# A change to a kernel

A Trainium2 kernel in raw Bass. Each change is traced through the code before it is run; then its result is given, and at the end why.

## The inputs

From the reference program:

~~~python
D_MODEL = 2048
BATCH = 1
SEQ = 256
DEPTH = 1
DEC_BATCH = 1
DEC_SEQ = 64
PAST_LEN = 512
CHUNK = 64
D_MIX = D_MODEL
GM_WIDTH = D_MIX // 2
GM_HEADS = 8
GM_HEAD_DIM = GM_WIDTH // GM_HEADS
GM_CHUNK = 128
M_WIDTH = D_MIX - GM_WIDTH
M_HEAD_DIM = 64
M_HEADS = M_WIDTH // M_HEAD_DIM
M_GROUPS = 4
M_STATE = 128
M_CONV = 4
CONV_DIM = M_WIDTH + 2 * M_GROUPS * M_STATE
SSD_CHUNK = CHUNK
IN_DIM = 2 * GM_WIDTH + M_WIDTH + CONV_DIM + M_HEADS
SPLITS = (GM_WIDTH, 2 * GM_WIDTH, 2 * GM_WIDTH + M_WIDTH, 2 * GM_WIDTH + M_WIDTH + CONV_DIM)
N_EGROUPS = 4
EXPERTS_PER_GROUP = 4
N_EXPERTS = N_EGROUPS * EXPERTS_PER_GROUP
TOP_K_INNER = 2
D_EXPERT = 512
N_MOD = 6
EPS = 1e-6
kernel_name = "hymba_gmlp_ssd_hmoe_stream_step"
~~~

The reference program's inputs, by name, type and shape:

~~~text
x_prompt: float32 [1, 256, 2048]
x_sample: float32 [1, 64, 2048]
state_ssm: float32 [1, 1, 16, 64, 128]
state_conv: float32 [1, 1, 3, 2048]
c_prompt: float32 [1, 2048]
c_sample: float32 [1, 2048]
norm1_g: float32 [1, 2048]
norm2_g: float32 [1, 2048]
w_ada: float32 [1, 2048, 12288]
b_ada: float32 [1, 12288]
w_in: float32 [1, 2048, 5136]
gm_ln_g: float32 [1, 1024]
gm_ln_b: float32 [1, 1024]
gm_w_s: float32 [1, 8, 128, 128]
gm_b_s: float32 [1, 8, 128]
conv_w: float32 [1, 4, 2048]
conv_b: float32 [1, 2048]
dt_bias: float32 [1, 16]
a_log: float32 [1, 16]
d_skip: float32 [1, 16]
mnorm_g: float32 [1, 1024]
w_out: float32 [1, 2048, 2048]
w_router_group: float32 [1, 2048, 4]
b_router_group: float32 [1, 4]
w_router_expert: float32 [1, 2048, 16]
b_router_expert: float32 [1, 16]
w_gate: float32 [1, 16, 2048, 512]
w_up: float32 [1, 16, 2048, 512]
w_down: float32 [1, 16, 512, 2048]
final_norm_g: float32 [2048]
~~~

## The kernel

This version passes the check below. Parts that the changes do not touch are left out, as marked.

~~~python
from contextlib import ExitStack
import concourse.bass as bass
from concourse import mybir
from concourse.alu_op_type import AluOpType as ALU
F32 = mybir.dt.float32
I32 = mybir.dt.int32
U32 = mybir.dt.uint32
ACT = mybir.ActivationFunctionType
AX = mybir.AxisListType
P = 128
D = 2048
KT = D // P
SEQ, DEC = 256, 64
TOK = SEQ + DEC
NT = [128, 128, 64]
OFF = [0, 128, 256]
STREAM = [0, 0, 1]
# ... lines 18 to 25 left out
N = 512
HALF = N // 2
FE = 512
NE = 16
# ... lines 30 to 36 stand in the diff
        self.i = self.per = self.base = None
    def loop(self, i, per):
        self.i, self.per, self.base = i, per, self.n
    def end(self, rounds):
        assert self.n == self.base + self.per, (self.n - self.base)
        self.n = self.base + self.per * rounds
        self.i = None
# ... lines 44 to 47 left out
def trunk(nc, x_prompt, x_sample, state_ssm, state_conv, c_prompt, c_sample, norm1_g, norm2_g, w_ada, b_ada,
# ... lines 49 to 52 left out
    with ctx:
        def sem(name):
            return ctx.enter_context(nc.semaphore(name))
        TOTAL = 53200
        arena = ctx.enter_context(nc.sbuf_tensor("arena", [P, TOTAL], F32))
        ptr = [0]
        def at(off, *dims):
            size = 1
            for d in dims:
                size *= d
            assert off + size <= TOTAL
            v = arena[:, off:off + size]
            if len(dims) == 2:
                v = v.rearrange("p (a b) -> p a b", a=dims[0])
            if len(dims) == 3:
                v = v.rearrange("p (a b c) -> p a b c", a=dims[0], b=dims[1])
            return v
        def take(*dims):
            size = 1
            for d in dims:
                size *= d
            off = ptr[0]
            ptr[0] += size
            return at(off, *dims)
        SLOT = 4096
        W0, W1, A0, A1, E0, E1 = range(6)
        ptr[0] = 4 * SLOT
        ident, upper, after, before, ones, iota = (take(P) for _ in range(6))
        cT = take(KT, 32)
        craw = take(2, KT)
        modrow = take(2, N)
        wdt = take(KT, HEADS)
        wr = take(KT, 20)
# ... lines 86 to 90 left out
        bada = take(6, KT)
        gn = take(2, KT)
        modp = take(2, 2, KT)
        modq = take(4, 2, KT)
# ... lines 95 to 98 left out
        st = take(96)
# ... lines 100 to 105 left out
        SA = R1 + 6144
# ... lines 107 to 111 left out
        MX = SA + 4608
        mixT = at(MX, 16, TOK)
        csto = at(MX, D)
        HT = MX + 5120
        hT = at(HT, KT, TOK)
# ... lines 117 to 127 left out
        WT = at(TE + 4096, 8, P)
        END = TE + 5120
# ... lines 130 to 138 stand in the diff
        slot_off = [0, SLOT, 2 * SLOT, 3 * SLOT, EB, EB + SLOT]
        slots_ada = [at(o, 2, D) for o in slot_off]
        slots_w = [at(o, 8, N) for o in slot_off]
        yrow = at(0, 6, D)
        Xe, XeT, Ye = at(HT, D), at(HT + 2048, KT, P), at(HT + 4096, D)
# ... lines 144 to 147 left out
        top1, top2, mask, gsel, prod = (take(3, NE) for _ in range(5))
        pay = take(3, COLS, 4)
        lg = take(3, 20)
# ... lines 151 to 163 stand in the diff
        slot_in = [sem(f"slot{k}_in") for k in range(6)]
        slot_used = [sem(f"slot{k}_used") for k in range(6)]
        x_in = [sem(f"x{j}_in") for j in range(3)]
        cond_in, rows_in, gmraw_in, straw_in, small_in = map(sem, ("cond_in", "rows_in", "gmraw_in", "straw_in", "small_in"))
        consts, pe_consts, cT_clear, cT_ready = map(sem, ("consts", "pe_consts", "cT_clear", "cT_ready"))
# ... lines 169 to 175 stand in the diff
        sa_x, sa_s, xs_out, scm_out, xdt_ready = map(sem, ("sa_x", "sa_s", "xs_out", "scm_out", "xdt_ready"))
        ta_ready, seg, e_out, m_ready, ydiag, yoff, y_read = map(
            sem, ("ta_ready", "seg", "e_out", "m_ready", "ydiag", "yoff", "y_read"))
# ... lines 179 to 181 left out
        lng_in, v_out, v_cen, v_sq, v_var, v_std, vn_ready, gmv_stored = map(
            sem, ("lng_in", "v_out", "v_cen", "v_sq", "v_var", "v_std", "vn_ready", "gmv_stored"))
# ... lines 184 to 192 stand in the diff
            sem, ("Pm_ready", "info", "idx_ready", "Xe_in", "XTp", "XeT_v", "XeT_s"))
        sil_out, hid_ready, HTp, hidT_ready, Ye_v, Ye_s, iout_ready, scattered, routed = map(
# ... lines 195 to 203 stand in the diff
                 2: ["sa0"], 3: ["sb0"], 4: ["sc0"], 5: ["sd0"], 7: ["se0"], 8: ["sf0", "sa1"],
                 9: ["sb1"], 10: ["sc1"], 11: ["sd1"], 12: ["se1"], 13: ["sf1", "sa2"],
                 14: ["sb2"], 15: ["sc2"], 16: ["sd2"], 17: ["se2"], 18: ["sf2", "mf", "ln"], 19: ["so"],
# ... lines 207 to 212 stand in the diff
        def _(sp):
# ... lines 214 to 216 left out
            def ada(slot, m, k):
                sp.dma_start(slots_ada[slot], w_ada_v[:, 2 * k:2 * k + 2, bass.ds(m * D, D)]).then_inc(slot_in[slot], 16)
# ... lines 219 to 270 left out
            sp.wait_ge(gmv_stored, 16)
            def expert(e, i):
# ... lines 273 to 278 stand in the diff
                    else:
                        w = w_gate if kind == "g" else w_up
                        src = w[0, bass.ds(e, 1)].rearrange("e (p t) n -> p (e t) n", t=KT)[:, 8 * half:8 * half + 8, :]
                        dst = slots_w[s]
# ... lines 283 to 287 left out
            passes = sp.value_load(nit[0:1, 0:1].bitcast(I32), min_val=1, max_val=PASSES)
# ... lines 289 to 293 left out
            ye_rows = ye_d.rearrange("(r h) (k n) -> r h k n", h=2, k=2)
            for j in range(3):
                for c in range(2):
# ... lines 297 to 303 stand in the diff
                sp.wait_ge(out_ready, j + 1)
                sp.dma_start(dst, x1[0:n, j, :]).then_inc(stored, 16)
            sp.wait_ge(stored, 48)
        @block.gpsimd
        def _(pool):
# ... lines 309 to 332 left out
            pool.dma_start(wdt, w_in[0].rearrange("(p t) n -> p t n", t=KT)[:, :, DT0:DT0 + HEADS]).then_inc(small_in, 16)
            pool.dma_start(wrg, w_router_group[0].rearrange("(p t) n -> p t n", t=KT)).then_inc(small_in, 16)
# ... lines 335 to 342 stand in the diff
                    pool.wait_ge(xin_out, 8 * i + (k + 2))
                    pool.tensor_copy(cst[:, bass.ds(c, 1), 0:3], xin[:, bass.ds(c, 1), SEQ:SEQ + 3])
                    pool.tensor_copy(cst[:, bass.ds(c, 1), 3:6], xin[:, bass.ds(c, 1), CW - 3:CW]).then_inc(raw_saved, 1)
# ... lines 346 to 353 stand in the diff
            pool.dma_start(lng[:, 0, :], gm_ln_g[0].partition_broadcast(P)).then_inc(lng_in, 16)
# ... lines 355 to 368 left out
            pool.wait_ge(slot_used[W1], 14)
            pool.wait_ge(gm_ready, 6)
# ... lines 371 to 419 stand in the diff
                act.activation(cT[:, :, b], craw[:, b, :], ACT.Silu).then_inc(cT_ready, 1)
            for j in range(3):
# ... lines 422 to 426 left out
                    act.wait_ge(ssq, j)
# ... lines 428 to 451 stand in the diff
                    if c == 0:
# ... lines 453 to 541 left out
            for n in range(4, 10):
                for quarter in range(4):
                    if quarter == 3:
# ... lines 545 to 565 stand in the diff
                    act.activation(h2T[:, 4 * q:4 * q + 4, OFF[j]:OFF[j] + NT[j]],
                                   PB[k % 4][:, :].rearrange("p (c l) -> p c l", c=4)[:, :, 0:NT[j]], ACT.Copy).then_inc(h2T_s, 1)
            act.wait_ge(gexp_in, 1)
            act.activation(gw, gw, ACT.Exp).then_inc(gexp, 1)
# ... lines 570 to 586 stand in the diff
                    i = NE * p + e
                    act.wait_ge(slot_used[E1], i + 1)
# ... lines 589 to 601 left out
        def _(pe):
            mm, tr = nc.tensor.matmul, nc.tensor.transpose
            def arrived(slot, uses):
                pe.wait_ge(slot_in[slot], 16 * uses)
            def ada(slot, t0):
                for t in (t0, t0 + 1):
                    for j in range(4):
                        last = mm(PB[7][32 * j:32 * j + 32, :], lhsT=cT[:, t, :], rhs=slots_ada[slot][:, t - t0, j * N:j * N + N],
                                  start=(t == 0), stop=(t == KT - 1))
                last.then_inc(slot_used[slot], 1)
            def tiles(banks, xT_, t, w, start, stop):
                for j in range(2):
                    mm(banks[j][:, :], lhsT=xT_[:, t, OFF[j]:OFF[j] + P], rhs=w, start=start, stop=stop)
                for k in range(2):
                    last = mm(banks[2][DEC * k:DEC * k + DEC, 0:HALF], lhsT=xT_[:, t, SEQ:TOK], rhs=w[:, HALF * k:HALF * k + HALF],
# ... lines 617 to 627 stand in the diff
                    if t == 0:
                        pe.wait_ge(xn, j + 1)
                    if t >= 4 and j == 0:
                        pe.wait_ge((hT_v, hT_s)[t % 2], (t - 4) // 2 + 1)
# ... lines 632 to 637 stand in the diff
            tr(PB[0][:, P:P + 16], rows16[0:16, :], ident[0:16, 0:16]).then_inc(rowsT, 1)
# ... lines 639 to 645 left out
            pe.wait_ge(hT_s, 7)
            for c in range(8):
# ... lines 648 to 654 stand in the diff
                for c in range(2):
                    pe.wait_ge(xin_out, 8 * i + (4 * c + 1))
                    if c == 0:
# ... lines 658 to 663 stand in the diff
                                          start=(half == 0 and t == 0), stop=(half == 1 and t == 7))
                        last.then_inc(slot_used[slot], 1)
# ... lines 666 to 817 left out
            with pe.Fori(0, 2) as i:
                for c, (sa, sb, na, nb) in enumerate(((A0, A1, 21, 21), (W0, W1, 15, 15))):
                    pe.wait_ge(outp_read, 6 * i + (3 * c + 1))
                    for half, slot, uses in ((0, sa, na), (1, sb, nb)):
                        arrived(slot, i + uses)
                        if half == 1 or c == 1:
                            pe.wait_ge(gT_out, 6)
# ... lines 825 to 850 stand in the diff
                    mm(PB[6][:, 16 * j:16 * j + 16], lhsT=before if k == j else ones, rhs=mask[:, k, :], start=(k == 0), stop=(k == j))
# ... lines 852 to 859 stand in the diff
                    last = mm(PB[7][:, 0:4], lhsT=Pm[:, j, :], rhs=pay[:, j, bass.ds(e, 1), :] if not isinstance(e, int) else pay[:, j, e, :],
                              start=(j == 0), stop=(j == 2))
                last.then_inc(info, 1)
# ... lines 863 to 869 left out
            def expert(i, few):
# ... lines 871 to 886 left out
# ... lines 887 to 892 stand in the diff
                for slot, t0 in ((W0, 0), (W1, 2)):
                    arrived(slot, i + 17)
                    for t in range(t0, t0 + 2):
                        for c in range(4):
# ... lines 897 to 901 left out
                            else:
                                last = mm(PB[2 + c // 2 + 2 * (c % 2)][:, :], lhsT=hidT[:, P * t:P * t + P], rhs=w,
                                          start=(t == 0), stop=(t == 3))
# ... lines 905 to 914 stand in the diff
# ... lines 915 to 920 left out
        def _(dve):
            V = nc.vector
            step = Steps(dve, dve_step)
            def col(k, n=1, r=P):
                return st[0:r, k:k + n]
# ... lines 926 to 945 left out
            for k in range(2):
                dve.wait_ge(gmT, k + 1)
                V.tensor_tensor(WT[:, 4 * k:4 * k + 4, :], PB[1 + k][:, :].rearrange("p (h t) -> p h t", h=4),
                                upper.unsqueeze(1).to_broadcast([P, 4, P]), ALU.mult).then_inc(gm_out_v, 1)
            dve.wait_ge(xT, 16)
# ... lines 951 to 967 stand in the diff
                    t = bass.ds(8 * i + k, 1)
# ... lines 969 to 1116 left out
            for n in range(4, 10):
                for quarter in range(4):
# ... lines 1119 to 1131 stand in the diff
                        n = NT[j]
                        cols = bass.ds(1024 * i + N * c, N)
# ... lines 1134 to 1136 left out
                        else:
                            for h in range(2):
                                q = slice(DEC * h, DEC * h + DEC)
                                last = V.tensor_tensor(tmp[0:n, HALF * h:HALF * h + HALF], PB[4 * c + j][q, 0:HALF],
# ... lines 1141 to 1186 stand in the diff
# ... lines 1187 to 1220 left out
            def c16(a):
                return a.to_broadcast([P, 3, NE])
# ... lines 1223 to 1252 stand in the diff
                V.scalar_tensor_tensor(slotno, fold, small[:, one(i)], iota, ALU.mult, ALU.add).then_inc(slotno_ready, 1)
                dve.wait_ge(slotno_ready, i + 1)
                for j in range(3):
                    last = V.tensor_scalar(Pm[:, j, :], slotno, rk[:, j, one(i)], None, ALU.is_equal)
# ... lines 1257 to 1298 stand in the diff
                V.tensor_tensor(x1[0:n, j, :], x1[0:n, j, :], r0, ALU.add).then_inc(xf_ready, 1)
# ... lines 1300 to 1328 left out
~~~

## The check

Each version is built for the chip and then run in the instruction-level simulator with its race detector on. The run must end, and the outputs must be finite and agree with the reference within bounds. A version can fail by a data race, a semaphore race, a deadlock, NaN or inf, wrong values, a read of memory that it has not written, or a refusal by the build. The simulator fills memory that was never written with NaN and refuses most reads of bytes that still belong to an earlier tile.

## Change 1, to the kernel above

~~~diff
--- before.py
+++ after.py
@@ -30,7 +30,7 @@
 EPS = 1e-6
 OOB = 4096
 PASSES = 3
-COLS = PASSES * NE + 2
+COLS = PASSES * NE + 3
 class Steps:
     def __init__(self, eng, sem):
         self.eng, self.sem, self.n = eng, sem, 0
@@ -130,9 +130,10 @@
         stout = at(SA, 16, P)
         x1 = at(R1, 3, D)
         g1b = at(SA, 2, D)
-        h2p = at(SA, 2, D)
+        sq4 = at(SA + 4096, N)
         h2T = mixT
         s2b, a2b = at(HT, 2, D), at(HT + 4096, 2, D)
+        h2p = [at(SA, D), at(SA + 2048, D), at(SLOT, D)]
         tmp = modrow[:, 0, :]
         EB = VB
         assert EB + 2 * SLOT == END
@@ -151,13 +152,13 @@
         gw, goh, eoh1, eoh2, ein, eq, w4 = (take(3, 4) for _ in range(7))
         rt = take(3, 8)
         rk = take(3, COLS)
-        gtab, itab, iin, iout, nit, tokm = take(COLS), take(COLS), take(1), take(2), take(2), take(3)
+        gtab, itab, iin, iout, nit, tokm = take(COLS), take(COLS), take(1), take(1), take(2), take(3)
         small, small_pe = take(COLS), take(COLS)
-        in_add, out_add, half_add = take(COLS), take(COLS), take(COLS)
+        out_mul, out_add = take(COLS), take(COLS)
         hi, fold = take(1), take(P)
         assert ptr[0] <= MX, ptr[0]
         PB = [ctx.enter_context(nc.psum_tensor(f"bank{i}", [P, N], F32)) for i in range(8)]
-        mod_d = nc.dram_tensor("mod_rows", (6, 2, D), F32).ap()
+        mod_d = nc.dram_tensor("mod_rows", (4, 2, D), F32).ap()
         modf_d = nc.dram_tensor("mod_final", (4, 2, D), F32).ap()
         h2_d = nc.dram_tensor("h2_rows", (TOK, D), F32).ap()
         ye_d = nc.dram_tensor("expert_rows", (4 * TOK, D // 2), F32).ap()
@@ -169,7 +170,8 @@
         ssq, var, std, xn = map(sem, ("ssq", "var", "std", "xn"))
         xT, hT_v, hT_s = map(sem, ("xT", "hT_v", "hT_s"))
         rowsT, rows_out, gmT, gm_out_v, stTp, st_out = map(sem, ("rowsT", "rows_out", "gmT", "gm_out_v", "stTp", "st_out"))
-        modrow_out, mod_stored, modp_in, h1_ready = map(sem, ("modrow_out", "mod_stored", "modp_in", "h1_ready"))
+        modrow_out, mod_stored, modT, mod_ready, h1_v, h1_s = map(
+            sem, ("modrow_out", "mod_stored", "modT", "mod_ready", "h1_v", "h1_s"))
         xin_out, raw_saved, conv_acc, conv_silu, pads = map(sem, ("xin_out", "raw_saved", "conv_acc", "conv_silu", "pads"))
         dtp, dt_read, adt_ready, cum, cum_out, spe = map(sem, ("dtp", "dt_read", "adt_ready", "cum", "cum_out", "spe"))
         cs_t, cs_out, cs_stored = map(sem, ("cs_t", "cs_out", "cs_stored"))
@@ -184,9 +186,10 @@
         mixp, mix_read, u_out, gm_ready, gT, gT_out = map(sem, ("mixp", "mix_read", "u_out", "gm_ready", "gT", "gT_out"))
         modq_in, modf_ready, modf_stored, g1_in, s2_in, xr_in = map(
             sem, ("modq_in", "modf_ready", "modf_stored", "g1_in", "s2_in", "xr_in"))
-        outp_read, x1_ready, ssq2, var2, std2, h2_ready, h2_stored = map(
-            sem, ("outp_read", "x1_ready", "ssq2", "var2", "std2", "h2_ready", "h2_stored"))
-        h2Tp, h2T_v, h2T_s, lgp, lg_read = map(sem, ("h2Tp", "h2T_v", "h2T_s", "lgp", "lg_read"))
+        outp_read, x1_ready, ssq2, var2, std2, rstd2, h2_ready, h2_sample, tab_clear = map(
+            sem, ("outp_read", "x1_ready", "ssq2", "var2", "std2", "rstd2", "h2_ready", "h2_sample", "tab_clear"))
+        h2_stored = [sem(f"h2_stored{j}") for j in range(3)]
+        h2Tp, h2T_v, h2T_s, lgp = map(sem, ("h2Tp", "h2T_v", "h2T_s", "lgp"))
         gexp, gexp_in, mask_ready, rankp, tables, xf_ready = map(
             sem, ("gexp", "gexp_in", "mask_ready", "rankp", "tables", "xf_ready"))
         Pm_ready, info, idx_ready, Xe_in, XTp, XeT_v, XeT_s = map(
@@ -195,9 +198,8 @@
             sem, ("sil_out", "hid_ready", "HTp", "hidT_ready", "Ye_v", "Ye_s", "iout_ready", "scattered", "routed"))
         tail_in, fsq, fvar, fstd, out_ready, stored = map(
             sem, ("tail_in", "fsq", "fvar", "fstd", "out_ready", "stored"))
-        yrow_in = [sem(f"yrow{j}_in") for j in range(3)]
-        a_ready, dt_abs, Xe_clear, gather_due, scatter_due, Ye_free = map(
-            sem, ("a_ready", "dt_abs", "Xe_clear", "gather_due", "scatter_due", "Ye_free"))
+        a_ready, dt_abs, Xe_clear, indirect_due, Ye_free = map(
+            sem, ("a_ready", "dt_abs", "Xe_clear", "indirect_due", "Ye_free"))
         dve_step, pool_step, iota_int, slotno_ready = map(sem, ("dve_step", "pool_step", "iota_int", "slotno_ready"))
         block = ctx.enter_context(nc.Block())
         HOOKS = {0: ["cs"], 1: ["cum"],
@@ -207,6 +209,8 @@
                  20: ["gm0"], 21: ["gm1"], 22: ["gm2"], 23: ["gu0"]}
         def pos(c):
             return 4 * (3 - c // 4) + c % 4
+        def by_t(a, out=False):
+            return a.rearrange("q (t p) -> q p t" if out else "q (p t) -> q p t", t=KT)
         def col_of(n):
             return XBC0 + 3 * N - N * n
         @block.sync
@@ -273,6 +277,9 @@
                 for s, kind, half in order:
                     if not isinstance(i, int) or before_moe[s]:
                         sp.wait_ge(slot_used[s], i + before_moe[s])
+                    if isinstance(i, int) and s == W1:
+                        sp.wait_ge(h2_stored[2], 16)
+                        sp.wait_ge(h2Tp, 12)
                     if kind == "d":
                         src = w_down[0, bass.ds(e, 1)].rearrange("e (t p) n -> p (e t) n", p=P)[:, 2 * half:2 * half + 2, :]
                         dst = slots_ada[s]
@@ -297,7 +304,7 @@
                     r = c * TOK + OFF[j]
                     for h in range(2):
                         sp.dma_start(yrow[0:NT[j], 2 * j + c, :].rearrange("q (k h n) -> q h k n", k=2, h=2)[:, h],
-                                     ye_rows[r:r + NT[j], h]).then_inc(yrow_in[j], 16)
+                                     ye_rows[r:r + NT[j], h]).then_inc(x_in[j], 16)
             for j in range(3):
                 n = NT[j]
                 dst = y_prompt[0, OFF[j]:OFF[j] + n, :] if j < 2 else y_sample[0]
@@ -335,8 +342,6 @@
             pool.dma_start(wre, w_router_expert[0].rearrange("(p t) n -> p t n", t=KT)).then_inc(small_in, 16)
             pool.dma_start(br[:, 0:4], b_router_group[0].partition_broadcast(P)).then_inc(small_in, 16)
             pool.dma_start(br[:, 4:20], b_router_expert[0].partition_broadcast(P)).then_inc(small_in, 16)
-            pool.wait_ge(mod_stored, 64)
-            pool.dma_start(modp, mod_d[0:2].rearrange("m b (p t) -> p m b t", t=KT)).then_inc(modp_in, 16)
             with pool.Fori(0, 2) as i:
                 for k in range(8):
                     c = 8 * i + k
@@ -346,8 +351,8 @@
             pool.wait_ge(cs_out, 4)
             pool.dma_start(conv_prompt[0, 0], csto[0:3, :]).then_inc(cs_stored, 16)
             pool.dma_start(conv_sample[0, 0], csto[3:6, :]).then_inc(cs_stored, 16)
-            pool.wait_ge(mod_stored, 192)
-            pool.dma_start(modq, mod_d[2:6].rearrange("m b (p t) -> p m b t", t=KT)).then_inc(modq_in, 16)
+            pool.wait_ge(mod_stored, 128)
+            pool.dma_start(modq, mod_d.rearrange("m b (p t) -> p m b t", t=KT)).then_inc(modq_in, 16)
             pool.wait_ge(modf_ready, 1)
             pool.dma_start(modf_d.rearrange("m b (p t) -> p m b t", t=KT), modq).then_inc(modf_stored, 16)
             pool.wait_ge(ydiag, 12)
@@ -371,49 +376,77 @@
             for b in range(2):
                 pool.dma_start(s2b[:, b, :], modf_d[1, b].partition_broadcast(P)).then_inc(s2_in, 16)
                 pool.dma_start(a2b[:, b, :], modf_d[2, b].partition_broadcast(P)).then_inc(s2_in, 16)
-            for j in range(3):
-                pool.wait_ge(h2_ready, j + 1)
-                pool.dma_start(h2_d[OFF[j]:OFF[j] + NT[j], :], h2p[0:NT[j], j % 2, :]).then_inc(h2_stored, 16)
-            pool.wait_ge(h2_stored, 48)
+            pool.wait_ge(s2_in, 64)
+            pool.wait_ge(h2_sample, 1)
+            o = by_t(h2p[2][0:DEC], out=True)
+            pool.tensor_tensor(o, o, by_t(a2b[0:DEC, 1, :]), ALU.mult).then_inc(h2_sample, 1)
+            pool.wait_ge(h2_sample, 2)
+            pool.tensor_tensor(o, o, by_t(s2b[0:DEC, 1, :]), ALU.add).then_inc(h2_sample, 1)
+            pool.wait_ge(h2_sample, 3)
+            pool.dma_start(h2_d[SEQ:TOK, :], h2p[2][0:DEC]).then_inc(h2_stored[2], 16)
+            pool.wait_ge(h2_stored[1], 16)
+            pool.wait_ge(h2Tp, 8)
+            pool.memset(arena[:, SA + 2048:MX], 0.0).then_inc(tab_clear, 1)
+            pool.wait_ge(h2_ready, 2)
+            pool.memset(Xe, 0.0).then_inc(Xe_clear, 1)
+            last_row, last_result, last_half = pool.to_reg(TOK - 1), pool.to_reg(2 * TOK - 1), pool.to_reg(4 * TOK - 1)
+            def few_of(i):
+                return pool.value_load(small_pe[0:1, slice(i, i + 1) if isinstance(i, int) else bass.ds(i, 1)].bitcast(I32), min_val=0, max_val=1)
+            def gather(i):
+                few = few_of(i)
+                def rows(n):
+                    pool.sem_inc(indirect_due, 1)
+                    pool.indirect_dma_start(out=Xe[0:n], out_offset=None, in_=h2_d,
+                                            in_offset=bass.IndirectOffsetOnAxis(ap=iin[0:n].bitcast(U32), axis=0),
+                                            bounds_check=last_row, oob_is_err=False).then_inc(Xe_in, 16)
+                with pool.If(few > 0):
+                    rows(64)
+                with pool.Else():
+                    rows(P)
+            def scatter(i):
+                few = few_of(i)
+                def rows(dst, src, last):
+                    pool.sem_inc(indirect_due, 1)
+                    pool.indirect_dma_start(out=dst, out_offset=bass.IndirectOffsetOnAxis(ap=iout.bitcast(U32), axis=0),
+                                            in_=src, in_offset=None, bounds_check=last, oob_is_err=False).then_inc(scattered, 16)
+                with pool.If(few > 0):
+                    rows(ye_d, Ye[:, 0:1024], last_half)
+                with pool.Else():
+                    rows(ye_d.rearrange("(r h) n -> r (h n)", h=2), Ye, last_result)
+            pool.wait_ge(Xe_clear, 1)
+            for k in range(3):
+                pool.wait_ge(h2_stored[k], 16)
+            pool.wait_ge(idx_ready, 1)
+            gather(0)
+            pool.sem_inc(Ye_free, 1)
             pool.wait_ge(tables, 1)
             passes = pool.value_load(nit[0:1, 0:1].bitcast(I32), min_val=1, max_val=PASSES)
-            last_row, last_half = pool.to_reg(TOK - 1), pool.to_reg(4 * TOK - 1)
-            def gather():
-                pool.sem_inc(gather_due, 1)
-                pool.indirect_dma_start(out=Xe, out_offset=None, in_=h2_d,
-                                        in_offset=bass.IndirectOffsetOnAxis(ap=iin.bitcast(U32), axis=0),
-                                        bounds_check=last_row, oob_is_err=False).then_inc(Xe_in, 16)
-            pool.wait_ge(Xe_clear, 1)
-            pool.wait_ge(idx_ready, 1)
-            gather()
-            pool.sem_inc(Ye_free, 1)
+            pool.wait_ge(idx_ready, 2)
+            pool.wait_ge(XTp, 4)
+            gather(1)
             with pool.Fori(0, passes) as p:
                 with pool.Fori(0, NE) as e:
                     i = NE * p + e
-                    pool.wait_ge(idx_ready, i + 2)
-                    pool.wait_ge(XTp, 4 * i + 4)
-                    gather()
+                    pool.wait_ge(idx_ready, i + 3)
+                    pool.wait_ge(XTp, 4 * i + 8)
+                    gather(i + 2)
                     pool.wait_ge(iout_ready, i + 1)
                     pool.wait_ge(Ye_v, 2 * i + 3)
                     pool.wait_ge(Ye_s, 2 * i + 3)
-                    pool.sem_inc(scatter_due, 1)
-                    for h in range(2):
-                        pool.indirect_dma_start(out=ye_d, out_offset=bass.IndirectOffsetOnAxis(ap=iout[:, h:h + 1].bitcast(U32), axis=0),
-                                                in_=Ye[:, 1024 * h:1024 * h + 1024], in_offset=None, bounds_check=last_half,
-                                                oob_is_err=False).then_inc(scattered, 16)
-                    pool.wait_ge(scattered, 32 * i + 32)
+                    scatter(i)
+                    pool.wait_ge(scattered, 16 * i + 16)
                     pool.sem_inc(Ye_free, 1)
-            pool.wait_ge(Xe_in, 16 * NE * passes + 16)
+            pool.wait_ge(Xe_in, 16 * NE * passes + 32)
             pool.sem_inc(routed, 1)
             pool.wait_ge(cs_stored, 32)
         @block.scalar
         def _(act):
             act.sem_inc(modrow_out, 1)
             act.sem_inc(xin_out, 1)
+            for b, src in enumerate((c_prompt, c_sample)):
+                act.dma_start(craw[:, b, :], src[0].rearrange("(p t) -> p t", t=KT)).then_inc(cond_in, 16)
             for j, (src, n) in enumerate(((x_prompt[0, 0:P, :], P), (x_prompt[0, P:SEQ, :], P), (x_sample[0], DEC))):
                 act.dma_start(x[0:n, j, :], src).then_inc(x_in[j], 16)
-            for b, src in enumerate((c_prompt, c_sample)):
-                act.dma_start(craw[:, b, :], src[0].rearrange("(p t) -> p t", t=KT)).then_inc(cond_in, 16)
             act.wait_ge(cond_in, 32)
             act.wait_ge(cT_clear, 1)
             for b in range(2):
@@ -428,24 +461,33 @@
                 act.activation(sq[0:n, :], x[0:n, j, :], ACT.Square, accum_out=st[0:n, j:j + 1]).then_inc(ssq, 1)
             act.wait_ge(var, 1)
             act.activation(st[:, 6:9], st[:, 3:6], ACT.Sqrt).then_inc(std, 1)
-            def modrow_move(m, buf, used):
+            def modrow_out_of_bank(buf, used):
                 act.wait_ge(slot_used[A1], used)
                 act.activation(modrow[:, buf, :], PB[7][:, :], ACT.Copy).then_inc(modrow_out, 1)
+            def modrow_move(m, buf, used):
+                modrow_out_of_bank(buf, used)
                 act.wait_ge(modrow_out, m + 2)
                 for b in range(2):
-                    act.dma_start(mod_d[bass.ds(m, 1), b].rearrange("m (j n) -> (m j) n", j=4),
+                    act.dma_start(mod_d[bass.ds(m - 2, 1), b].rearrange("m (j n) -> (m j) n", j=4),
                                   modrow[b:b + 97:32, buf, :]).then_inc(mod_stored, 16)
-            modrow_move(0, 0, 2)
-            modrow_move(1, 1, 4)
+            modrow_out_of_bank(0, 2)
             for t in range(1, KT, 2):
                 act.wait_ge(xT, t + 1)
                 act.activation(hT[:, t, :], PB[3 + t % 4][:, 0:TOK], ACT.Copy).then_inc(hT_s, 1)
             act.wait_ge(stTp, 2)
             for k in range(2):
                 act.activation(stT[:, 1, k * N:k * N + N], PB[3 + k][:, :], ACT.Copy).then_inc(st_out, 1)
+            modrow_out_of_bank(1, 4)
+            act.wait_ge(mod_ready, 2)
+            act.wait_ge(hT_v, 8)
+            for t in range(2, KT, 3):
+                for b, (o, n) in enumerate(((0, SEQ), (SEQ, DEC))):
+                    last = act.activation(hT[:, t, o:o + n], hT[:, t, o:o + n], ACT.Identity,
+                                          scale=modp[:, 1, b, t:t + 1], bias=modp[:, 0, b, t:t + 1])
+                last.then_inc(h1_s, 1)
             act.wait_ge(small_in, 176)
             act.activation(hb[:, 1, :], hb[:, 1, :], ACT.Exp).then_inc(a_ready, 1)
-            act.wait_ge(mod_stored, 64)
+            act.wait_ge(mod_ready, 1)
             with act.Fori(0, 2) as i:
                 for c in range(2):
                     act.wait_ge(slot_used[W1], 2 * i + (5 + c))
@@ -545,21 +587,29 @@
                         evac(n)
                         if n in (5, 7):
                             if n == 5:
-                                act.wait_ge(mod_stored, 128)
+                                act.wait_ge(mod_stored, 64)
                             modrow_move((n + 3) // 2, (n - 5) // 2, 4 + 2 * (n + 1))
                     for name in HOOKS.get(4 * (n - 4) + quarter, []):
                         hook(name)
             hook("gu1")
-            for j in range(3):
-                n = NT[j]
-                act.wait_ge(x1_ready, 1)
-                if j:
-                    act.wait_ge(ssq2, j)
-                act.activation(h2p[0:n, 1, :], x1[0:n, j, :], ACT.Square,
-                               accum_out=st[0:n, j:j + 1]).then_inc(ssq2, 1)
+            act.sem_inc(ssq2, 1)
+            with act.Fori(0, 2) as i:
+                for c in range(2):
+                    for j in range(3):
+                        n = NT[j]
+                        act.wait_ge(x1_ready, 6 * i + (3 * c + j + 1))
+                        act.wait_ge(ssq2, 6 * i + (3 * c + j + 1))
+                        act.activation(sq4[0:n], x1[0:n, j, bass.ds(1024 * i + N * c, N)], ACT.Square,
+                                       accum_out=st[0:n, bass.ds(6 * i + (3 * c + j), 1)]).then_inc(ssq2, 1)
             act.wait_ge(var2, 1)
             act.activation(st[:, 6:9], st[:, 3:6], ACT.Sqrt).then_inc(std2, 1)
+            act.wait_ge(slot_used[W1], 16)
+            act.wait_ge(rstd2, 1)
+            act.activation(by_t(h2p[2][0:DEC], out=True), by_t(x1[0:DEC, 2, :]), ACT.Copy, scale=st[0:DEC, 11:12]).then_inc(h2_sample, 1)
             for k in range(3 * 4):
+                if k in (0, 4):
+                    act.wait_ge(h2_ready, k // 4 + 1)
+                    act.dma_start(h2_d[OFF[k // 4]:OFF[k // 4] + P, :], h2p[k // 4]).then_inc(h2_stored[k // 4], 16)
                 if k % 2:
                     j, q = k // 4, k % 4
                     act.wait_ge(h2Tp, k + 1)
@@ -570,17 +620,17 @@
             act.wait_ge(gexp_in, 2)
             act.activation(rt[:, :, 2:3], rt[:, :, 1:2], ACT.Exp).then_inc(gexp, 1)
             act.wait_ge(gexp_in, 2)
-            act.wait_ge(h2_stored, 48)
+            act.wait_ge(h2_stored[0], 16)
             for b in range(2):
                 act.dma_start(g2b[:, b, :], modf_d[3, b].partition_broadcast(P)).then_inc(tail_in, 16)
             act.dma_start(gfin, final_norm_g.partition_broadcast(P)).then_inc(tail_in, 16)
-            act.wait_ge(tables, 1)
-            passes = act.value_load(nit[0:1, 0:1].bitcast(I32), min_val=1, max_val=PASSES)
             def xt_out(i):
                 for k in (1, 3):
                     act.wait_ge(XTp, 4 * i + (k + 1))
                     act.activation(XeT[:, 4 * k:4 * k + 4, :], PB[2 + k][:, :].rearrange("p (c l) -> p c l", c=4), ACT.Copy).then_inc(XeT_s, 1)
             xt_out(0)
+            act.wait_ge(tables, 1)
+            passes = act.value_load(nit[0:1, 0:1].bitcast(I32), min_val=1, max_val=PASSES)
             act.sem_inc(Ye_s, 1)
             with act.Fori(0, passes) as p:
                 with act.Fori(0, NE) as e:
@@ -617,11 +667,9 @@
                               start=start, stop=stop)
                 return last
             pe.wait_ge(cT_ready, 2)
-            with pe.Fori(0, 2) as m:
-                pe.wait_ge(modrow_out, m + 1)
-                for k in range(8):
-                    arrived(k % 4, 2 * m + (k // 4 + 1))
-                    ada(k % 4, 2 * k)
+            for k in range(8):
+                arrived(k % 4, k // 4 + 1)
+                ada(k % 4, 2 * k)
             pe.wait_ge(pe_consts, 1)
             for t in range(KT):
                 for j in range(3):
@@ -632,6 +680,10 @@
                     n = NT[j]
                     last = tr(PB[3 + t % 4][:, OFF[j]:OFF[j] + n], x[0:n, j, :].rearrange("q (p t) -> q t p", t=KT)[:, t, :], ident[0:n, 0:n])
                 last.then_inc(xT, 1)
+            pe.wait_ge(modrow_out, 2)
+            for k in range(4):
+                arrived(k, 3)
+                ada(k, 2 * k)
             pe.wait_ge(rows_in, 80)
             for c in range(16):
                 tr(PB[0][:, 8 * pos(c):8 * pos(c) + 8], rows8[0:8, c * P:c * P + P], ident[0:8, 0:8])
@@ -648,7 +700,19 @@
                 last = tr(PB[3 + c // 4][:, P * (c % 4):P * (c % 4) + P], straw[:, c, :], ident)
                 if c % 4 == 3:
                     last.then_inc(stTp, 1)
-            pe.wait_ge(h1_ready, 1)
+            for k in range(4, 8):
+                arrived(k % 4, 4)
+                ada(k % 4, 2 * k)
+            pe.wait_ge(modrow_out, 3)
+            pe.wait_ge(hT_v, 8)
+            pe.wait_ge(hT_s, 8)
+            for m in range(2):
+                for t in range(KT):
+                    for j in range(4):
+                        q = slice(32 * j, 32 * j + 32)
+                        last = mm(PB[6][q, 384 + 32 * m + 2 * t:386 + 32 * m + 2 * t], lhsT=modrow[q, m, t::KT], rhs=ident[q, 32 * j:32 * j + 2],
+                                  start=True, stop=True)
+            last.then_inc(modT, 1)
             pe.wait_ge(rows_out, 1)
             pe.wait_ge(gm_out_v, 2)
             with pe.Fori(0, 2) as i:
@@ -658,6 +722,9 @@
                         pe.wait_ge(st_out, 2)
                     for half, slot in ((0, W0), (1, W1)):
                         arrived(slot, 2 * i + (5 + c))
+                        if c == 0:
+                            pe.wait_ge(h1_v, (6, 11)[half])
+                            pe.wait_ge(h1_s, (2, 5)[half])
                         for ch in range(4):
                             for t in range(8):
                                 last = mm(PB[ch][:, 0:TOK], lhsT=slots_w[slot][:, t, ch * P:ch * P + P], rhs=hT[:, 8 * half + t, :],
@@ -825,26 +892,33 @@
                         for k, t in enumerate(range(8, 16) if half == 0 else (4, 5, 6, 7, 0, 1, 2, 3)):
                             last = tiles(PB[4 * c:4 * c + 3], mixT, t, slots_w[slot][:, t % 8, :], half == 0 and k == 0, half == 1 and k == 7)
                         last.then_inc(slot_used[slot], 1)
+            def logits(j):
+                pe.wait_ge(h2T_v, 2 * j + 2)
+                pe.wait_ge(h2T_s, 2 * j + 2)
+                for t in range(KT):
+                    last = mm(PB[7][0:NT[j], 32 * j:32 * j + 20], lhsT=h2T[:, t, OFF[j]:OFF[j] + NT[j]], rhs=wr[:, t, :],
+                              start=(t == 0), stop=(t == KT - 1))
+                last.then_inc(lgp, 1)
             for k in range(12):
                 j, q = k // 4, k % 4
                 n = NT[j]
                 if q == 0:
-                    pe.wait_ge(h2_ready, j + 1)
+                    if j < 2:
+                        pe.wait_ge(h2_ready, j + 1)
+                    else:
+                        pe.wait_ge(h2_sample, 3)
                 if k == 0:
                     pe.wait_ge(outp_read, 16)
                 if k >= 4:
                     pe.wait_ge((h2T_v, h2T_s)[k % 2], (k - 4) // 2 + 1)
                 for c in range(4):
                     t = 4 * q + c
-                    last = tr(PB[k % 4][:, P * c:P * c + n], h2p[0:n, j % 2, P * t:P * t + P], ident[0:n, 0:n])
+                    last = tr(PB[k % 4][:, P * c:P * c + n], h2p[j][0:n, P * t:P * t + P], ident[0:n, 0:n])
                 last.then_inc(h2Tp, 1)
-            for j in range(3):
-                pe.wait_ge(h2T_v, 2 * j + 2)
-                pe.wait_ge(h2T_s, 2 * j + 2)
-                for t in range(KT):
-                    last = mm(PB[7][0:NT[j], 32 * j:32 * j + 20], lhsT=h2T[:, t, OFF[j]:OFF[j] + NT[j]], rhs=wr[:, t, :],
-                              start=(t == 0), stop=(t == KT - 1))
-            last.then_inc(lgp, 1)
+                if k == 7:
+                    logits(0)
+            logits(1)
+            logits(2)
             pe.wait_ge(mask_ready, 1)
             for j in range(3):
                 for k in range(j + 1):
@@ -852,8 +926,6 @@
             for k in range(3):
                 last = mm(PB[6][:, 48:64], lhsT=ones, rhs=mask[:, k, :], start=(k == 0), stop=(k == 2))
             last.then_inc(rankp, 1)
-            pe.wait_ge(tables, 1)
-            passes = pe.value_load(nit[0:1, 0:1].bitcast(I32), min_val=1, max_val=PASSES)
             def slot_info(i, e):
                 pe.wait_ge(Pm_ready, i + 1)
                 for j in range(3):
@@ -887,6 +959,7 @@
                 for t in range(2 if few else 4):
                     last = tr(PB[6][:, P * t:P * t + P], hid[:, P * t:P * t + P], ident)
                 last.then_inc(HTp, 1)
+                slot_info(i + 2, i + 2)
                 pe.wait_ge(hidT_ready, i + 1)
                 pe.wait_ge(XeT_v, 2 * i + 4)
                 pe.wait_ge(XeT_s, 2 * i + 4)
@@ -905,10 +978,12 @@
                     last.then_inc(slot_used[slot], 1)
             slot_info(0, 0)
             transpose_rows(0)
+            slot_info(1, 1)
+            pe.wait_ge(tables, 1)
+            passes = pe.value_load(nit[0:1, 0:1].bitcast(I32), min_val=1, max_val=PASSES)
             with pe.Fori(0, passes) as p:
                 with pe.Fori(0, NE) as e:
                     i = NE * p + e
-                    slot_info(i + 1, i + 1)
                     few = pe.value_load(small_pe[0:1, bass.ds(i, 1)].bitcast(I32), min_val=0, max_val=1)
                     pe.wait_ge(XeT_v, 2 * i + 2)
                     pe.wait_ge(XeT_s, 2 * i + 2)
@@ -951,17 +1026,21 @@
             step(V.memset(xin[:, :, 0:3], 0.0))
             V.tensor_copy(xin[:, :, 3 + SEQ:6 + SEQ], cwT[:, :, 5:8]).then_inc(pads, 1)
             dve.wait_ge(small_in, 176)
-            dve.wait_ge(modp_in, 16)
-            for k in range(2):
-                step(V.tensor_tensor(modp[:, k], modp[:, k], bada[:, k:k + 1, :].to_broadcast([P, 2, KT]), ALU.add))
-            step(V.scalar_tensor_tensor(modp[:, 1], modp[:, 1], 1.0, gn[:, 0:1, :].to_broadcast([P, 2, KT]), ALU.add, ALU.mult))
             V.tensor_copy(wr[:, :, 0:4], wrg)
             V.tensor_copy(wr[:, :, 4:20], wre)
+            dve.wait_ge(modT, 1)
+            for k in range(2):
+                step(V.tensor_tensor(modp[:, k], PB[6][:, 384 + 32 * k:416 + 32 * k].rearrange("p (t b) -> p b t", b=2),
+                                     bada[:, k:k + 1, :].to_broadcast([P, 2, KT]), ALU.add))
+            V.scalar_tensor_tensor(modp[:, 1], modp[:, 1], 1.0, gn[:, 0:1, :].to_broadcast([P, 2, KT]), ALU.add, ALU.mult).then_inc(mod_ready, 2)
+            dve.wait_ge(mod_ready, 2)
             dve.wait_ge(hT_s, 8)
             for t in range(KT):
+                if t % 3 == 2:
+                    continue
                 for b, (o, n) in enumerate(((0, SEQ), (SEQ, DEC))):
                     last = V.tensor_scalar(hT[:, t, o:o + n], hT[:, t, o:o + n], modp[:, 1, b, t:t + 1], modp[:, 0, b, t:t + 1], ALU.mult, ALU.add)
-            last.then_inc(h1_ready, 1)
+                last.then_inc(h1_v, 1)
             with dve.Fori(0, 2) as i:
                 step.loop(i, 8 * 3)
                 for k in range(8):
@@ -1119,13 +1198,12 @@
                     for name in HOOKS.get(4 * (n - 4) + quarter, []):
                         hook(name)
             hook("gu1")
-            dve.wait_ge(mod_stored, 192)
+            dve.wait_ge(mod_stored, 128)
             V.memset(tmp, 0.0).then_inc(outp_read, 4)
             dve.wait_ge(outp_read, 4)
             dve.wait_ge(g1_in, 32)
             dve.wait_ge(xr_in, 48)
             with dve.Fori(0, 2) as i:
-                step.loop(i, 6)
                 for c, slot in enumerate((A1, W1)):
                     dve.wait_ge(slot_used[slot], i + (21, 15)[c])
                     for j in range(3):
@@ -1141,46 +1219,39 @@
                                                        g1b[q, 1, bass.ds(1024 * i + (N * c + HALF * h), HALF)], ALU.mult)
                         last.then_inc(outp_read, 1)
                         dve.wait_ge(outp_read, k)
-                        step(V.tensor_tensor(x1[0:n, j, cols], x1[0:n, j, cols], tmp[0:n], ALU.add))
-                step.end(2)
-            V.memset(col(0, 3), 1.0).then_inc(x1_ready, 1)
-            dve.wait_ge(ssq2, 3)
+                        V.tensor_tensor(x1[0:n, j, cols], x1[0:n, j, cols], tmp[0:n], ALU.add).then_inc(x1_ready, 1)
+                        dve.wait_ge(x1_ready, 6 * i + (3 * c + j + 1))
+            dve.wait_ge(ssq2, 13)
+            V.tensor_tensor(col(0, 3), col(0, 3), col(3, 3), ALU.add)
+            step(V.tensor_tensor(col(6, 3), col(6, 3), col(9, 3), ALU.add))
+            step(V.tensor_tensor(col(0, 3), col(0, 3), col(6, 3), ALU.add))
             V.tensor_scalar(col(3, 3), col(0, 3), 1.0 / D, EPS, ALU.mult, ALU.add).then_inc(var2, 1)
             dve.wait_ge(std2, 1)
-            step(V.reciprocal(col(9, 3), col(6, 3)))
+            V.reciprocal(col(9, 3), col(6, 3)).then_inc(rstd2, 1)
+            dve.wait_ge(rstd2, 1)
             dve.wait_ge(s2_in, 64)
-            def by_t(a):
-                return a.rearrange("q (p t) -> q p t", t=KT)
             def h2_out(k):
                 j, q = k // 4, k % 4
                 dve.wait_ge(h2Tp, k + 1)
                 V.tensor_copy(h2T[:, 4 * q:4 * q + 4, OFF[j]:OFF[j] + NT[j]],
                               PB[k % 4][:, :].rearrange("p (c l) -> p c l", c=4)[:, :, 0:NT[j]]).then_inc(h2T_v, 1)
-            for j in range(3):
-                n = NT[j]
-                if j == 2:
-                    dve.wait_ge(h2_stored, 32)
-                    dve.wait_ge(h2Tp, 4)
-                o = h2p[0:n, j % 2, :].rearrange("q (t p) -> q p t", t=KT)
-                b = STREAM[j]
-                step(V.scalar_tensor_tensor(o, by_t(x1[0:n, j, :]), col(9 + j, 1, n), by_t(a2b[0:n, b, :]), ALU.mult, ALU.mult))
-                V.tensor_tensor(o, o, by_t(s2b[0:n, b, :]), ALU.add).then_inc(h2_ready, 1)
+            for j in range(2):
+                o = by_t(h2p[j], out=True)
+                step(V.scalar_tensor_tensor(o, by_t(x1[:, j, :]), col(9 + j), by_t(a2b[:, 0, :]), ALU.mult, ALU.mult))
+                V.tensor_tensor(o, o, by_t(s2b[:, 0, :]), ALU.add).then_inc(h2_ready, 1)
                 if j:
-                    h2_out(4 * j - 4)
-                    h2_out(4 * j - 2)
-            h2_out(8)
-            h2_out(10)
-            dve.wait_ge(h2_ready, 3)
-            dve.wait_ge(h2_stored, 48)
-            step(V.memset(arena[:, SA + 2048:MX], 0.0))
-            V.memset(Xe, 0.0).then_inc(Xe_clear, 1)
+                    h2_out(0)
+                    h2_out(2)
+            for k in (4, 6, 8, 10):
+                h2_out(k)
+            dve.wait_ge(tab_clear, 1)
             V.tensor_scalar(tokm, tok, 1.0, -float(OOB), ALU.mult, ALU.add)
             V.tensor_scalar(hi, tok[:, 0:1], 63.5, None, ALU.is_gt)
             V.tensor_scalar(fold, iota, 63.5, -64.0, ALU.is_gt, ALU.mult)
             step(V.memset(rk, -1.0))
             for k in range(3):
                 V.tensor_scalar(w4[:, k, :], iota[:, 0:4], -1.0, 4.0, ALU.mult, ALU.add)
-            dve.wait_ge(lgp, 1)
+            dve.wait_ge(lgp, 3)
             for j in range(3):
                 last = V.tensor_tensor(lg[0:NT[j], j, :], PB[7][0:NT[j], 32 * j:32 * j + 20], br[0:NT[j], :], ALU.add)
             step(last)
@@ -1223,30 +1294,22 @@
             step(V.tensor_tensor(gsel, top1, c16(rt[:, :, 6:7]), ALU.mult))
             step(V.tensor_tensor(prod, top2, c16(rt[:, :, 7:8]), ALU.mult))
             step(V.tensor_tensor(gsel, gsel, prod, ALU.add))
-            for p in range(PASSES):
+            def payload(p):
                 c = slice(NE * p, NE * p + NE)
                 step(V.tensor_copy(pay[:, :, c, 0], c16(tokm.unsqueeze(2))))
                 step(V.scalar_tensor_tensor(pay[:, :, c, 1], top2, float(TOK), c16(tokm.unsqueeze(2)), ALU.mult, ALU.add))
-                step(V.tensor_scalar(pay[:, :, c, 1], pay[:, :, c, 1], 2.0, None, ALU.mult))
                 step(V.tensor_copy(pay[:, :, c, 2], gsel))
-            dve.wait_ge(rankp, 1)
             ranks = PB[6][:, 0:48].rearrange("p (j e) -> p j e", j=3)
-            for p in range(PASSES):
+            def rank(p):
+                c = slice(NE * p, NE * p + NE)
                 step(V.scalar_tensor_tensor(prod, ranks, 1.0 - P * p, mask, ALU.add, ALU.mult))
-                step(V.tensor_scalar(rk[:, :, NE * p:NE * p + NE], prod, -1.0, None, ALU.add))
-            for p in range(PASSES):
-                step(V.tensor_scalar(small[:, NE * p:NE * p + NE], PB[6][:, 48:64], P * p + 64.5, None, ALU.is_lt))
-            V.tensor_copy(small_pe.bitcast(I32), small)
-            V.tensor_scalar(half_add, small, float(OOB), 1.0, ALU.mult, ALU.add)
-            step(V.tensor_scalar(out_add, small, hi, None, ALU.mult))
-            V.tensor_scalar(in_add, out_add, float(OOB), float(OOB), ALU.mult, ALU.add)
-            step(V.tensor_scalar(out_add, out_add, float(2 * OOB), None, ALU.add))
-            step(V.tensor_reduce(rt[:, 0, 0:1], PB[6][:, 48:64], AX.X, ALU.max))
-            step(V.tensor_scalar(rt[:, 0, 1:2], rt[:, 0, 0:1], float(2 * P), 1.0, ALU.is_gt, ALU.add))
-            step(V.tensor_scalar(rt[:, 0, 0:1], rt[:, 0, 0:1], float(P), None, ALU.is_gt))
-            V.tensor_tensor(nit[:, 0:1].bitcast(I32), rt[:, 0, 0:1], rt[:, 0, 1:2], ALU.add).then_inc(tables, 1)
-            dve.wait_ge(tables, 1)
-            passes = dve.value_load(nit[0:1, 0:1].bitcast(I32), min_val=1, max_val=PASSES)
+                step(V.tensor_scalar(rk[:, :, c], prod, -1.0, None, ALU.add))
+                step(V.tensor_scalar(small[:, c], PB[6][:, 48:64], P * p + 64.5, None, ALU.is_lt))
+            def slot_tables(c):
+                V.tensor_copy(small_pe[:, c].bitcast(I32), small[:, c])
+                step(V.tensor_scalar(out_mul[:, c], small[:, c], 1.0, None, ALU.add))
+                step(V.tensor_scalar(out_add[:, c], small[:, c], hi, None, ALU.mult))
+                step(V.scalar_tensor_tensor(out_add[:, c], out_mul[:, c], float(OOB), out_add[:, c], ALU.mult, ALU.add))
             def one(i):
                 return slice(i, i + 1) if isinstance(i, int) else bass.ds(i, 1)
             def pick(i):
@@ -1257,42 +1320,55 @@
                 last.then_inc(Pm_ready, 1)
             def indices(i):
                 dve.wait_ge(info, i + 1)
-                V.tensor_tensor(itab[:, one(i)], PB[7][:, 1:2], out_add[:, one(i)], ALU.add)
+                V.scalar_tensor_tensor(itab[:, one(i)], PB[7][:, 1:2], out_mul[:, one(i)], out_add[:, one(i)], ALU.mult, ALU.add)
                 V.tensor_copy(gtab[:, one(i)], PB[7][:, 2:3])
-                V.tensor_tensor(iin.bitcast(U32), PB[7][:, 0:1], in_add[:, one(i)], ALU.add).then_inc(idx_ready, 1)
+                V.tensor_scalar(iin.bitcast(U32), PB[7][:, 0:1], float(OOB), None, ALU.add).then_inc(idx_ready, 1)
+            payload(0)
+            dve.wait_ge(rankp, 1)
+            rank(0)
+            slot_tables(slice(0, NE))
+            pick(0)
+            indices(0)
+            for p in range(1, PASSES):
+                payload(p)
+                rank(p)
+            slot_tables(slice(NE, COLS))
+            step(V.tensor_reduce(rt[:, 0, 0:1], PB[6][:, 48:64], AX.X, ALU.max))
+            step(V.tensor_scalar(rt[:, 0, 1:2], rt[:, 0, 0:1], float(2 * P), 1.0, ALU.is_gt, ALU.add))
+            step(V.tensor_scalar(rt[:, 0, 0:1], rt[:, 0, 0:1], float(P), None, ALU.is_gt))
+            V.tensor_tensor(nit[:, 0:1].bitcast(I32), rt[:, 0, 0:1], rt[:, 0, 1:2], ALU.add).then_inc(tables, 1)
+            dve.wait_ge(tables, 1)
+            passes = dve.value_load(nit[0:1, 0:1].bitcast(I32), min_val=1, max_val=PASSES)
             def xt_out(i):
                 for k in (0, 2):
                     dve.wait_ge(XTp, 4 * i + (k + 1))
                     V.tensor_copy(XeT[:, 4 * k:4 * k + 4, :], PB[2 + k][:, :].rearrange("p (c l) -> p c l", c=4)).then_inc(XeT_v, 1)
-            pick(0)
-            indices(0)
             pick(1)
             xt_out(0)
+            indices(1)
+            pick(2)
             dve.sem_inc(Ye_v, 1)
             dve.sem_inc(hid_ready, 1)
             with dve.Fori(0, passes) as p:
                 with dve.Fori(0, NE) as e:
                     i = NE * p + e
-                    dve.wait_ge(Xe_in, 16 * i + 16)
-                    indices(i + 1)
-                    pick(i + 2)
-                    dve.wait_ge(idx_ready, i + 1)
-                    dve.wait_ge(Ye_free, i + 1)
-                    V.tensor_copy(iout[:, 0:1].bitcast(U32), itab[:, one(i)])
-                    V.tensor_tensor(iout[:, 1:2].bitcast(U32), itab[:, one(i)], half_add[:, one(i)], ALU.add).then_inc(iout_ready, 1)
                     dve.wait_ge(slot_used[A1], i + 23)
                     dve.wait_ge(sil_out, i + 1)
                     V.scalar_tensor_tensor(hid, PB[1][:, :], gtab[:, one(i)], sil, ALU.mult, ALU.mult).then_inc(hid_ready, 1)
                     xt_out(i + 1)
                     dve.wait_ge(HTp, i + 1)
                     V.tensor_copy(hidT, PB[6][:, :]).then_inc(hidT_ready, 1)
+                    indices(i + 2)
+                    pick(i + 3)
+                    dve.wait_ge(Ye_free, i + 1)
+                    V.tensor_copy(iout.bitcast(U32), itab[:, one(i)]).then_inc(iout_ready, 1)
                     dve.wait_ge(slot_used[W1], i + 17)
                     for k in (0, 2):
                         V.tensor_copy(Ye[:, k * N:k * N + N], PB[2 + k][:, :]).then_inc(Ye_v, 1)
             dve.wait_ge(tail_in, 48)
             for j in range(3):
                 n, b = NT[j], STREAM[j]
-                dve.wait_ge(yrow_in[j], 64)
+                dve.wait_ge(x_in[j], 80)
                 r0, r1 = yrow[0:n, 2 * j, :], yrow[0:n, 2 * j + 1, :]
                 step(V.tensor_tensor(r0, r0, r1, ALU.add))
                 step(V.tensor_tensor(r0, r0, g2b[0:n, b, :], ALU.mult))
~~~

### Trace

1. Diff inventory.
- COLS 50 to 51.
- `sq4` at SA+4096, and `h2p` as three buffers (SA, SA+2048, SLOT).
- `iout` is one column; `out_mul` replaces `in_add` and `half_add`; `mod_d` has 4 rows.
- New semaphores `modT, mod_ready, h1_v, h1_s, rstd2, h2_sample, tab_clear, h2_stored[3], indirect_due`; `x_in` reused for yrow.
- SP: extra waits before W1.
- Pool: modp load gone, sample-tile multiply and add, memsets, If-selected gather and scatter, gathers two ahead.
- ACT: modrow 0 and 1 stay on chip, a third of the hT scaling, squares inside the projection loop, h2 stores.
- PE: split ada, small matmuls into PB[6] columns 384..447, early logits, slot_info two ahead.
- DVE: matching changes, staged tables.

2. Space. The tables change by pay +12, rk +3, gtab/itab +2, small +2, iout -1, and 150 to 102 for the add tables. That is a net shrink of 30 columns, so `assert ptr[0] <= MX` cannot newly fail. `sq4` ends at SA+4608, exactly MX.

3. First ada. Slots k%4 at k=0..7 leave slot_used[A1]=2, which ACT awaits before copying PB[7]; modrow_out goes 1 to 2. PE waits 2 before m=1. Uses 3 and 4 of each slot leave slot_used[A1]=4; ACT copies buffer 1 and modrow_out is 3. The loop's `arrived(slot, 2 * i + (5 + c))` still matches four prior uses. Could the open m=1 group in PB[7] be disturbed? Printed transposes between its halves go to PB[0], PB[3] and PB[4]; lines 639 to 645 are left out.

4. The modT matmuls. For j, lhsT=modrow[32j.., m, t::16] is 32x32 and rhs is two identity columns. Output partition 32j+a, column 384+32m+2t+b, gets row 32j+b, element 16a+t. The model index is 512j+16a+t = 16(32j+a)+t, matching "(p t)". DVE reads "(t b) -> b t": correct. All modrow rows come from a full PB[7] copy, so zero weights meet no NaN if cT's pad is cleared, as `cT_clear` indicates.

5. Bank legality there. PB[6] held xT transposes in columns 0..319; PE waits hT_v 8 and hT_s 8 first. Four different row tiles write one bank. The Trainium skill's TensorE and PSUM pages allow starts 0/32/64/96, and the measured collision needs one bank x quadrant; here row tile j writes only quadrant j. AWS's wording quoted there is stricter (no different row tiles in one bank at once), so some risk remains. Each result is a single start/stop matmul, so bit clearing loses nothing.

6. hT scaling. DVE takes t=0,1,3,4,6,7,9,10,12,13,15: six below 8, eleven in all. ACT takes 2,5,8,11,14: two, then five. PE waits (6,11) and (2,5). Is ACT's own evacuation of t=5 ordered before its rescaling? mod_ready follows modT, which followed PE's hT_s 8. Ordered. The PB[6] read precedes mod_ready, and PE proceeds only after h1_v.

7. Stored mod rows are now m=2..5 at index m-2, 32 increments each. For m=4 the wait is 64; the final 128 matches Pool and DVE. Buffers 0 and 1 are free for m=2,3 because ACT waits mod_ready 1, which follows PE's read.

8. Square sums. ssq2 starts at 1 and waits run 6i+3c+j+1 = 1..12; DVE waits 13. x1_ready runs 1..12. With i=1,c=1,j=2 the column is 11. tmp is rewritten only after DVE waits on its own x1_ready. The removed step loop had exactly six steps per round, the x1 adds, so Steps stays consistent.

9. Is `V.memset(col(0, 3), 1.0)` missed? Rows 64..127 of columns 2,5,8,11 are not written by these squares. Columns 6..8 were written over all partitions by the first Sqrt from 3..5. Initialisation of columns 0..5 and 9..11 lies in omitted lines; the first norm's full-height Sqrt suggests finite values, and no output uses those rows. Residual risk only. The three folding adds are in order: the step after the second also covers the first on a strict FIFO engine.

10. h2p[2] lies in slot W1. ACT waits slot_used[W1] 16, the last projection use (i=1: 15+1). h2_sample goes ACT 1, Pool 2, Pool 3, each waited. PE and the store wait 3. SP refills W1 only after h2_stored[2] 16 and h2Tp 12; neither depends on that refill. Layout: ACT writes position t*128+p from p*16+t, and Pool uses the same view of a2b and s2b.

11. PE/ACT/DVE around h2. At k=4 PE needs h2T_v 1, from h2_out(0), which DVE reaches after h2_ready 2. At k=7 logits(0) needs 2 and 2, produced from h2Tp 3 and 4. k=8 needs h2_sample 3 and h2T_v 3. No cycle. lgp reaches 3 and DVE waits 3. PB[7] is otherwise untouched.

12. Pool memset of SA+2048..MX waits h2_stored[1] and h2Tp 8; sq4's last write precedes h2_sample 1. Xe's memset overlaps s2b[0], whose readers end by h2_ready 2. DVE touches the tables only after tab_clear. ACT's g2b and gfin loads now wait h2_stored[0] alone; gexp_in 2 follows logits(2), hence Pool's reads and all transposes. Those buffers' addresses are left out, so only a store still reading h2p[1] or h2p[2] could matter.

13. Index arithmetic. Small expert: 2(r-4096)+hi+8192 = 2r+hi, the half-row. Large: r-4096+4096 = r, bound 639. Empty slots give 8192 or 4096, both dropped. Gather gives token or 4096 against 319. Few-case rows 64..127 of Xe are left stale, as their former out-of-range indices left them.

14. Pipeline. DVE: pick0, indices0, pick1, xt_out0, indices1, pick2; then indices(i+2), pick(i+3). PE: info0, rows0, info1; then info(i+2) after HTp. At i=0 Pm_ready 3 exists and DVE awaits info 3 after giving hidT_ready, so neither blocks. At i=47 pick uses column 50, inside 51; its small is zero from the clear and rk is -1.

15. Does indices(i+2) overwrite iin under gather(i+1)? DVE has passed xt_out(i+1), whose XTp requires the gathered rows; the PE wait on Xe_in is in omitted lines. Pool gathers i+2 after idx_ready i+3 and XTp 4i+8. PB[7] is rewritten only after Pm_ready, issued behind DVE's reads. The removed idx_ready self-wait is covered: pick's slotno_ready wait comes after each itab/gtab write.

16. PB[6] ranks are now read late, but PE first overwrites PB[6] in the loop, behind `tables`. small_pe columns 0 and 1 are written before idx_ready 1. Later columns precede `tables`, which Pool awaits before its loop.

17. Ends. Scatter adds 16 per trip and the wait is 16i+16. Gathers total N+2, matching 16N+32. x_in is 16+64=80. Ye_free i+1 follows scatter i-1, protecting iout.

18. Weighing. No printed line yields a fault. The riskiest access is iin and Xe reuse with gathers two ahead, closed by `pool.wait_ge(XTp, 4 * i + 8)` and xt_out(i+1) before indices(i+2). Smaller doubts are the row-tiled writes into PB[6] and the unseen first-norm rows. The version is expected to pass.

Verdict before the run: it passes the check (chance of passing: 80 in 100).

### Result

The version passed the check.

## Why change 1 passed

A near version failed with a data race:

~~~text
RaceCondition: Single-core race (core 0)
READ(arena) without proper synchronization with prior op WRITE(arena) that updates small_in to 128, but this READ only waited on small_in >= 0. The prior op is SDMA packets on SWDGE queue 0 (qPoolDynamic) engines 0,1,2,3,4,5,6,7,8,9,10,11,12,13,14,15 (#14 on engine 0).
Prior Instruction I-400 :  PL DMACopy out=[dt.float32@arena_set+19299:[[53200, 128], [1, 64]]] in=[dt.float32@in_w_router_group_dram_set:[[64, 128], [1, 64]]] queue=qPoolDynamic mode=Copy oob_is_err=True cce_op=AluOpType.bypass single_packet=False ant_dge_precooked=False  update:S[small_in]+=16
[cut]
~~~

From that version to this one:

~~~diff
--- before.py
+++ after.py
@@ -1026,4 +1026,5 @@
             step(V.memset(xin[:, :, 0:3], 0.0))
             V.tensor_copy(xin[:, :, 3 + SEQ:6 + SEQ], cwT[:, :, 5:8]).then_inc(pads, 1)
+            dve.wait_ge(small_in, 176)
             V.tensor_copy(wr[:, :, 0:4], wrg)
             V.tensor_copy(wr[:, :, 4:20], wre)
~~~

The weakest spot is where the DVE copies the router weights. The change deletes the `modp_in` wait and moves both copies up, ahead of `dve.wait_ge(modT, 1)`. Their inputs `wrg` and `wre` come from Pool-queue DMAs, each raising `small_in` by 16. The line that keeps this right is the retained `dve.wait_ge(small_in, 176)`, directly in front of `V.tensor_copy(wr[:, :, 0:4], wrg)`. It also covers the later reads of `br`.

The near version lacks exactly that line. Its message says a READ of `arena` "only waited on small_in >= 0" although the prior DMA, reading `in_w_router_group_dram_set`, takes `small_in` to 128. The lines that differ make `wrg` the operand. From 128, the printed order gives `wre` 144 and the two `br` loads 160 and 176, so 176 covers all of them. The old kernel was protected by the same `small_in` wait.

The rule comes from the message and the DMA page: a read must be ordered behind the full completion count, because issue order proves no landing. The `modT` wait would not serve, since it stands after the copies and comes from PE matmuls on `modrow` and `ident`.

For the rest, the counts in the printed code agree with their waits.

The trace in hindsight. The forecast was right. No step decided the case the near run exposes: the trace never mentions `small_in`, `wrg` or `wre`, though the copies sit beside the removed `modp_in` wait. Steps 6 to 8, 10, 11, 14 and 17 close the other ordering risks, and their counts hold on recount.

Step 13, "Empty slots give 8192 or 4096": in a small expert the upper half, where `hi` is 1, gives 8193. That is dropped too.

Steps 3, 9, 12 and 15 lean in part on left-out lines. The pass settles those doubts for the simulator. It also settles there step 5's doubt about four row tiles writing PB[6], but not on the chip, where AWS's wording is stricter than the measured collision.

To carry over. When a change drops one DMA wait and moves reads of loaded buffers upward, match each read buffer to its own load's semaphore and check that the full count is waited before the first read.
